# A change to a kernel

A Trainium2 kernel in Tile for eight cores. Each change is traced through the code before it is run; then its result is given, and at the end why.

## The inputs

From the reference program:

~~~python
D_MODEL = 2048
BATCH = 1
SEQ = 512
DEPTH = 1
MEM_LEN = 256
HEAD_DIM = 128
MOBA_HEADS = 8
MOBA_BLOCK = 256
MOBA_TOPK = 3
MOBA_Q_CHUNK = 16
DIL_CONFIGS = ((128, 1), (512, 4), (2048, 16))
DIL_HEADS_PER_GROUP = 4
MEM_HEADS = 4
MEM_HEAD_DIM = 256
ROPE_THETA = 10000.0
RMS_EPS = 1e-6
NEG = -1e30
N_BRANCH = 3
W_A = MOBA_HEADS * HEAD_DIM
W_B_QKV = len(DIL_CONFIGS) * DIL_HEADS_PER_GROUP * HEAD_DIM
W_B_OUT = DIL_HEADS_PER_GROUP * HEAD_DIM
W_M = MEM_HEADS * MEM_HEAD_DIM
IN_SPLITS = (W_A, W_A, W_A, W_A, W_B_QKV, W_B_QKV, W_B_QKV, W_B_OUT, W_M, W_M, N_BRANCH * D_MODEL)
IN_WIDTH = sum(IN_SPLITS)
kernel_name = "hybrid_moba_dilated_memory_gated"
_drawn_inputs = setup_float32
def setup_float32(seed: int = 0) -> dict:
    key = jax.random.key(0)
    ks = jax.random.split(key, 11)
    f32 = jnp.float32
    x = jax.random.normal(ks[0], (BATCH, SEQ, D_MODEL), f32)
    mem = jax.random.normal(ks[1], (BATCH, MEM_LEN, D_MODEL), f32)
    norm_in_g = 1.0 + 0.05 * jax.random.normal(ks[2], (DEPTH, D_MODEL), f32)
    norm_mem_g = 1.0 + 0.05 * jax.random.normal(ks[3], (D_MODEL,), f32)
    w_in = jax.random.normal(ks[4], (DEPTH, D_MODEL, IN_WIDTH), f32) * D_MODEL ** -0.5
    w_mem_kv = jax.random.normal(ks[5], (DEPTH, D_MODEL, 2 * W_M), f32) * D_MODEL ** -0.5
    w_proj_a = jax.random.normal(ks[6], (DEPTH, W_A, D_MODEL), f32) * W_A ** -0.5
    w_proj_b = jax.random.normal(ks[7], (DEPTH, W_B_OUT, D_MODEL), f32) * W_B_OUT ** -0.5
    w_proj_m = jax.random.normal(ks[8], (DEPTH, W_M, D_MODEL), f32) * W_M ** -0.5
    w_out = jax.random.normal(ks[9], (DEPTH, D_MODEL, D_MODEL), f32) * D_MODEL ** -0.5
    norm_final_g = 1.0 + 0.05 * jax.random.normal(ks[10], (D_MODEL,), f32)
    return {"x": x, "mem": mem, "norm_in_g": norm_in_g, "norm_mem_g": norm_mem_g,
            "w_in": w_in, "w_mem_kv": w_mem_kv, "w_proj_a": w_proj_a, "w_proj_b": w_proj_b,
            "w_proj_m": w_proj_m, "w_out": w_out, "norm_final_g": norm_final_g}
def setup_float32(seed=0):
    import zlib
    import numpy as np
    out = dict(_drawn_inputs(seed))
    spreads = {}
    factors = {'norm_in_g': 7.58, 'norm_mem_g': 8.0}
    for name, (base, spread) in spreads.items():
        noise = np.random.default_rng([zlib.crc32(name.encode()), seed]).standard_normal(out[name].shape)
        drawn = base * np.exp(spread * noise) if base else spread * noise
        out[name] = __import__('jax').numpy.asarray(drawn.astype(out[name].dtype))
    for name, factor in factors.items():
        out[name] = (out[name] * factor).astype(out[name].dtype)
    return out
def setup_inputs():
    return {k: jnp.asarray(v).astype(jnp.bfloat16) for k, v in setup_float32(0).items()}
~~~

## The kernel

This version passes the check below. Parts that the changes do not touch are left out, as marked.

~~~python
import numpy as np
import ml_dtypes
from concourse import bass, mybir
from concourse.libnrt import PhysicalAddress, get_dma_mask_from_physical, logical_to_physical_core_id
BF, F16, F32 = mybir.dt.bfloat16, mybir.dt.float16, mybir.dt.float32
AF = mybir.ActivationFunctionType
OP = mybir.AluOpType
AX = mybir.AxisListType
ALL8 = ("core_a", "core_b", "hbm")
P = 128
NK = 16
D = 2048
EPS = 1e-6
NEG = -1e30
QA, KA, VA, ZA, QB, KB, VB, ZB, QM, ZM, GT = (
    0, 1024, 2048, 3072, 4096, 5632, 7168, 8704, 9216, 10240, 11264)
def input_shard_spec():
    return {
        "w_proj_a": (None, None, ALL8),
        "w_proj_b": (None, None, ALL8),
# ... lines 21 to 26 stand in the diff
    pos = np.arange(512)
    seq = 2 * (pos % 256) + pos // 256
    half = 64
    inv = (np.float32(10000.0) ** (-np.arange(half, dtype=np.float32) / np.float32(half))).astype(np.float32)
    ang = (seq.astype(np.float32)[:, None] * inv[None, :]).astype(np.float32)
    cos = np.cos(ang).astype(np.float32).T
    sin = np.sin(ang).astype(np.float32).T
    rope = np.concatenate([np.concatenate([cos, cos], 0), np.concatenate([sin, sin], 0)], 1)
    perm = np.zeros((P, P), np.float32)
    for m in range(64):
        perm[m + 64, m] = -1.0
        perm[m, m + 64] = 1.0
    ident = np.eye(P, dtype=np.float32)
    s_q = seq.reshape(4, P)
    mask_a = np.zeros((P, 4, 512), np.float32)
    for qt in range(4):
        mask_a[:, qt, :] = np.where(seq[None, :] <= s_q[qt][:, None], 0.0, NEG)
    mask_b = np.zeros((2, P, 1536), np.float32)
    for par in range(2):
        own = 2 * np.arange(256) + par
        for t in range(2):
            sq = own[t * P:(t + 1) * P][:, None]
            allk = seq if t else np.concatenate([seq[0:128], seq[256:384]])
            ownk = own[: (t + 1) * P]
            parts = []
            for keys, win, dil in ((allk, 128, 1), (ownk, 512, 4), (ownk, 2048, 16)):
                dl = sq - keys[None, :]
# ... lines 54 to 62 left out
def kernel(tc, ins, outs):
    nc = tc.nc
    out = outs[0][0]
    x, mem, w = ins["x"][0], ins["mem"][0], ins["w_in"][0]
    rope_np, perm_np, ident_np, mask_a_np, mask_b_np = _tables()
    rope_d = nc.inline_tensor(rope_np, name="rope_tab")
    perm_d = nc.inline_tensor(perm_np, name="perm_tab")
    ma_d = nc.inline_tensor(mask_a_np, name="mask_a_tab")
    mb_d = nc.inline_tensor(mask_b_np, name="mask_b_tab")
    pid = nc.sync.partition_id()
    vpid = nc.vector.partition_id()
    vpar, vpair = vpid % 2, vpid // 2
    par = pid % 2
    pair = pid // 2
    c128 = lambda base: bass.ds(base + pid * P, P)
    h128 = lambda base: bass.ds(base + pair * P, P)
    groups = [list(range(8))]
    RW = 272
    with (
        tc.sbuf_pool(name="one", bufs=1) as one,
        tc.sbuf_pool(name="wp", bufs=8) as wpool,
        tc.sbuf_pool(name="wk", bufs=2) as wk,
        tc.psum_pool(name="ps", bufs=1) as ps,
    ):
        def acc(n=512):
# ... lines 88 to 119 stand in the diff
            nc.sync.dma_start(out=t[:], in_=src[:, :, sl])
            return t
# ... lines 122 to 127 stand in the diff
            nc.sync.dma_start(out=ropeo[:, i * 256:(i + 1) * 256],
                              in_=rope_d[:, bass.ds(i * 512 + par * 256, 256)])
        perm = one.tile([P, P], F16, name="perm")
        nc.sync.dma_start(out=perm[:], in_=perm_d[:, :])
        w_kb0 = load_w(wv, h128(KB))
        w_vb0 = load_w(wv, h128(VB))
        w_mkv = load_w(kvv, slice(0, 256), True)
        wx = one.tile([P, NK, 512], BF, name="wx", tag="xs")
        w_ka = load_at(wx[:, :, 0:128], c128(KA))
        rope_t = one.tile([P, 1024], F16, name="rope", tag="u10")
        nc.sync.dma_start(out=rope_t[:], in_=rope_d[:, :])
        w_qa = load_at(wx[:, :, 128:256], c128(QA))
        maska = one.tile([P, 4, 512], BF, name="maska", tag="u11")
        nc.sync.dma_start(out=maska[:], in_=ma_d[:, :].rearrange("p (q s) -> p q s", q=4))
        w_va = load_at(wx[:, :, 256:384], c128(VA))
        w_za = load_at(wx[:, :, 384:512], c128(ZA))
        w_kb1 = load_w(wv, h128(KB + 512))
        w_kb2 = load_w(wv, h128(KB + 1024))
        w_vb1 = load_w(wv, h128(VB + 512))
        w_vb2 = load_w(wv, h128(VB + 1024))
        w_qb = [load_w(wv, h128(QB + g * 512)) for g in range(3)]
        w_qm = load_w(wv, bass.ds(QM + pair * 256, 256), True)
        w_zb = load_w(wv, h128(ZB))
        w_zm = load_w(wv, bass.ds(ZM + pair * 256, 256), True)
        maskb = one.tile([P, 1536], BF, name="maskb")
        nc.sync.dma_start(out=maskb[:], in_=mb_d[bass.ds(par * P, P), :])
        wlate = one.tile([P, 32, 256], BF, name="wlate", tag="wg")
        wpa, wpm, wo = wlate[:, 0:8], wlate[:, 8:16], wlate[:, 16:32]
        wpb = one.tile([P, 4, 256], BF, name="wpb")
        for dst, nm in ((wpm, "w_proj_m"), (wpa, "w_proj_a"), (wpb[:], "w_proj_b")):
            nc.sync.dma_start(out=dst, in_=ins[nm][0].rearrange("(k p) c -> p k c", p=P))
        wgb = load_w(wv, bass.ds(GT + D + pid * 256, 256), True)
        nc.sync.dma_start(out=wo, in_=ins["w_out"][0].rearrange("(k p) c -> p k c", p=P))
        gf = one.tile([P, 256], BF, name="gf")
        nc.sync.dma_start(out=gf[:], in_=ins["norm_final_g"][:].unsqueeze(0).broadcast_to([P, 256]))
# ... lines 163 to 270 stand in the diff
            n = len(wts) * P
# ... lines 272 to 280 stand in the diff
            nc.scalar.copy(out=q16[:], in_=a[:, 0:n])
            rot = tp([P, n], F32)
            nc.tensor.matmul(rot[:], lhsT=perm[:], rhs=q16[:], start=True, stop=True)
            t1 = wk.tile([P, n], F16, name="t1", tag="t1")
            nc.vector.tensor_tensor(out=t1[:], in0=q16[:], in1=cs, op=OP.mult)
            t2 = wk.tile([P, n], F16, name="t2", tag="t2")
            nc.vector.tensor_tensor(out=t2[:], in0=rot[:], in1=sn, op=OP.mult)
            return nc.vector.tensor_tensor(out=dst, in0=t1[:], in1=t2[:], op=OP.add)
        def silu2(a, n, dst):
            t = wk.tile([P, n], F16, name="zt", tag="zt")
            nc.scalar.activation(out=t[:], in_=a[:, 0:n], func=AF.Tanh, scale=0.5)
            nc.vector.scalar_tensor_tensor(out=dst, in0=t[:], scalar=1.0, in1=a[:, 0:n], op0=OP.add, op1=OP.mult)
        def softmax(sm, n, mx, sc, tag="pj"):
            nb = wk.tile([P, 1], F32, name="nb", tag="nb", bufs=4)
            nc.vector.tensor_scalar(out=nb[:], in0=mx, scalar1=-sc, scalar2=None, op0=OP.mult)
            pr = wk.tile([P, n], F16, name="pr", tag=tag)
            l = wk.tile([P, 1], F32, name="l", tag="l", bufs=4)
            nc.scalar.activation(out=pr[:], in_=sm, func=AF.Exp, bias=nb[:], scale=sc, accum_out=l[:])
            rl = wk.tile([P, 1], F32, name="rl", tag="rl", bufs=4)
            nc.vector.reciprocal(out=rl[:], in_=l[:])
            nc.vector.tensor_scalar(out=pr[:], in0=pr[:], scalar1=rl[:], scalar2=None, op0=OP.mult)
            return pr
        def masked(sm, a, mask, mx):
            nc.vector.tensor_tensor_reduce(out=sm, in0=a, in1=mask, scale=1.0, scalar=-3e38,
                                           op0=OP.add, op1=OP.max, accum_out=mx)
        def transposed(pr, nblk, dst=None):
            if dst is None:
                pt = wk.tile([P, nblk, P], F16, name="pt", tag="pt")
                dst = pt[:]
            for g in range(0, nblk, 4):
                m = min(4, nblk - g)
                t_ps = tp([P, m, P], F16)
                for b in range(m):
                    nc.tensor.transpose(t_ps[:, b, :], pr[:, (g + b) * P:(g + b + 1) * P], idh[:])
                nc.vector.tensor_copy(out=dst[:, g:g + m, :], in_=t_ps[:])
            return dst
# ... lines 317 to 337 stand in the diff
        kv0 = one.tile([P, 2, 512], F16, name="kv0")
        yA = one.tile([P, 8, 512], BF, name="yA", tag="ms")
        with tc.collective(replica_groups=groups, shared_outs=[yM[:], yB[:], yA[:]], sems=3, stream="mid") as cc:
            def gather(i, dst, src, pat):
# ... lines 342 to 352 stand in the diff
                full = qt % 2 == 1
                n = 512 if full else 256
                a = acc()
                if full:
                    rhs, mk_ = ka[:], maska[:, qt, :]
                else:
                    rhs = ka[:].rearrange("p (r i) -> p r i", r=2)[:, :, 0:P]
                    mk_ = maska[:, qt, :].rearrange("p (r i) -> p r i", r=2)[:, :, 0:P]
                av = a[:, 0:n] if full else a[:, 0:n].rearrange("p (r i) -> p r i", r=2)
                nc.tensor.matmul(av, lhsT=qa[:, qt * P:(qt + 1) * P], rhs=rhs, start=True, stop=True)
                sm = wk.tile([P, n], F32, name="sm", tag="sm")
                mx = wk.tile([P, 1], F32, name="mx", tag="mx", bufs=4)
                masked(sm[:] if full else sm[:].rearrange("p (r i) -> p r i", r=2), av, mk_, mx[:])
                return softmax(sm[:], n, mx[:], sc)
            def a_out(qt, pr):
                tiles = [0, 1, 2, 3] if qt % 2 else [0, 2]
                pt = transposed(pr, len(tiles))
                for b, vt in enumerate(tiles):
# ... lines 371 to 398 stand in the diff
                mvt = one.tile([P, 2, 256], F16, name="mvt", tag="smkv")
                nc.vector.tensor_copy(out=mvt[:].rearrange("p e m -> p (e m)"), in_=mkva[:, bass.ds(vpair + 4, 1), :].rearrange("p o c -> p (o c)"))
                nc.vector.tensor_copy(out=kv0[:], in_=kv0a[:, bass.ds(vpair * 2, 2), :])
            mv_ps = tp([P, 2, 2, P], F16)
            for mt in range(2):
                for et in range(2):
                    nc.tensor.transpose(mv_ps[:, mt, et, :], mvt[:, et, mt * P:(mt + 1) * P], idh[:])
            mv = one.tile([P, 2, 256], F16, name="mv")
            nc.vector.tensor_copy(out=mv[:].rearrange("p t c -> p (t c)"), in_=mv_ps[:].rearrange("p t e c -> p (t e c)"))
            s_m = []
            for t in range(2):
                a = acc()
                for et in range(2):
                    nc.tensor.matmul(a[:, 0:256], lhsT=qmT[:, et, t * P:(t + 1) * P], rhs=mk[:, et, :],
                                     start=(et == 0), stop=(et == 1))
                s_m.append(a)
            ptm = one.tile([P, 2, 2, P], F16, name="ptm")
            pr_m = []
            for t in range(2):
                mx = wk.tile([P, 1], F32, name="mx", tag="mx", bufs=4)
                nc.vector.tensor_reduce(out=mx[:], in_=s_m[t][:, 0:256], axis=AX.X, op=OP.max)
                pr_m.append(softmax(s_m[t][:, 0:256], 256, mx[:], 1.0 / 16.0, "prm"))
            kb0 = kv0[:, :, 0:256]
            vb0 = lambda r, ih: kv0[:, r, 256 + ih * P:256 + (ih + 1) * P]
            s0 = acc()
            nc.tensor.matmul(s0[:, 0:256].rearrange("p (r i) -> p r i", r=2), lhsT=qb[0][:, 0:P],
                             rhs=kb0[:, :, 0:P], start=True, stop=True)
            nc.tensor.matmul(s0[:, 256:384], lhsT=qb[1][:, 0:P], rhs=kb1[:, 0:P], start=True, stop=True)
            nc.tensor.matmul(s0[:, 384:512], lhsT=qb[2][:, 0:P], rhs=kb2[:, 0:P], start=True, stop=True)
            s1a, s1b = acc(), acc()
            nc.tensor.matmul(s1a[:].rearrange("p (r i) -> p r i", r=2), lhsT=qb[0][:, P:256], rhs=kb0, start=True, stop=True)
            nc.tensor.matmul(s1b[:, 0:256], lhsT=qb[1][:, P:256], rhs=kb1[:], start=True, stop=True)
            nc.tensor.matmul(s1b[:, 256:512], lhsT=qb[2][:, P:256], rhs=kb2[:], start=True, stop=True)
            sm0 = wk.tile([P, 512], F32, name="sm0", tag="sm")
            mx0 = wk.tile([P, 1], F32, name="mx", tag="mx", bufs=4)
            masked(sm0[:], s0[:], maskb[:, 0:512], mx0[:])
            pr0 = softmax(sm0[:], 512, mx0[:], sc)
            sm1 = wpool.tile([P, 1024], F32, name="sm1", tag="w", bufs=7)
            m2 = wk.tile([P, 2], F32, name="m2", tag="m2")
            masked(sm1[:, 0:512], s1a[:], maskb[:, 512:1024], m2[:, 0:1])
            masked(sm1[:, 512:1024], s1b[:], maskb[:, 1024:1536], m2[:, 1:2])
            mx1 = wk.tile([P, 1], F32, name="mx", tag="mx", bufs=4)
# ... lines 441 to 447 stand in the diff
            for et in range(2):
                a = acc()
                for mt in range(2):
                    nc.tensor.matmul(a[:, 0:256], lhsT=mv[:, mt, et * P:(et + 1) * P],
                                     rhs=ptm[:, mt, :, :].rearrange("p t q -> p (t q)"), start=(mt == 0), stop=(mt == 1))
# ... lines 453 to 459 stand in the diff
                    vts = [vb0(0, 0), vb0(1, 0), vg[:, 0, 0:P], vg[:, 0, P:]]
                else:
                    vts = [vb0(r, ih) for r in range(2) for ih in range(2)]
                    vts += [vg[:, 0, 0:P], vg[:, 1, 0:P], vg[:, 0, P:], vg[:, 1, P:]]
                pt = transposed(pr, len(vts))
                for b, vt in enumerate(vts):
                    nc.tensor.matmul(yb_ps[:, t * P:(t + 1) * P], lhsT=vt, rhs=pt[:, b, :],
                                     start=(b == 0), stop=(b == len(vts) - 1))
            def proj_am(hf, dt):
                a = acc()
                dsl = slice(dt * P, (dt + 1) * P)
                for j in range(8):
                    nc.tensor.matmul(a[:, 256:512], lhsT=wpm[:, j, dsl], rhs=yM[:, (j // 2) * 2 + hf, j % 2, :],
                                     start=(j == 0), stop=(j == 7))
                for j in range(8):
                    nc.tensor.matmul(a[:, 0:256], lhsT=wpa[:, j, dsl], rhs=yA[:, j, hf * 256:(hf + 1) * 256],
                                     start=(j == 0), stop=(j == 7))
                u = one.tile([P, 2, 256], F32, name=f"u{hf}{dt}", tag=f"u{hf}{dt}")
                for br, o in ((0, 0), (2, 1)):
                    nc.vector.scalar_tensor_tensor(out=u[:, o, :], in0=tgt[:, br, dt, hf * 256:(hf + 1) * 256], scalar=1.0,
                                                   in1=a[:, o * 256:(o + 1) * 256], op0=OP.add, op1=OP.mult)
# ... lines 481 to 487 stand in the diff
            b_out(1, pr1)
            yb = one.tile([P, 256], BF, name="yb")
            nc.vector.tensor_tensor(out=yb[:], in0=yb_ps[:, 0:256], in1=zbt[:], op=OP.mult)
# ... lines 491 to 497 stand in the diff
                masks = [get_dma_mask_from_physical(c, chip[0]) for c in chip]
# ... lines 499 to 505 stand in the diff
        with tc.issue_after(gate_b(1).ins):
            warm = wk.tile([P, 1], F32, name="warm", tag="sf")
            nc.scalar.activation(out=warm[:], in_=epst[:], func=AF.Sqrt)
# ... lines 509 to 515 stand in the diff
                for dt in range(2):
                    a = acc()
                    for j in range(4):
                        nc.tensor.matmul(a[:, 0:256], lhsT=wpb[:, j, dt * P:(dt + 1) * P],
                                         rhs=yB[:, 2 * j + hf, :], start=(j == 0), stop=(j == 3))
                    tb = wk.tile([P, 256], F32, name="tb", tag="q16")
                    nc.vector.scalar_tensor_tensor(out=tb[:], in0=tgt[:, 1, dt, hf * 256:(hf + 1) * 256], scalar=1.0,
                                                   in1=a[:, 0:256], op0=OP.add, op1=OP.mult)
                    nc.vector.tensor_tensor(out=mg[:, :, dt, :], in0=us[dt][:, 0, :].rearrange("p (t q) -> p t q", t=2),
                                            in1=tb[:].rearrange("p (t q) -> p t q", t=2), op=OP.add)
                for ih in range(2):
                    t = 2 * hf + ih
                    gather(4 + t, mallt[:, t], mg[:, ih].rearrange("p d q -> p (d q)"), "R p q -> S p R q")
            late2 = tc.manual_schedule(engines={mybir.EngineType.DVE, mybir.EngineType.Activation})
            late2.__enter__()
            def x_new(t):
                a = acc()
                for j in range(8):
                    for dt in range(2):
                        nc.tensor.matmul(a[:, 0:256], lhsT=mallt[:, t, j, dt * P:(dt + 1) * P], rhs=wo[:, 2 * j + dt, :],
                                         start=(dt == 0 and j == 0), stop=(dt == 1 and j == 7))
                xn = wk.tile([P, 256], F32, name="xn", tag="t1")
                nc.vector.scalar_tensor_tensor(out=xn[:], in0=a[:, 0:256], scalar=0.25, in1=xres[:, t, :], op0=OP.mult, op1=OP.add)
                snd = rcvt[:, t, 0, :]
# ... lines 540 to 546 stand in the diff
                nc.vector.tensor_reduce(out=ssf[:], in_=rcv[:, :, 128:129].rearrange("p r o -> p (r o)"), axis=AX.X, op=OP.add)
                sf = wk.tile([P, 1], F32, name="sf", tag="sf")
                nc.scalar.activation(out=sf[:], in_=ssf[:], func=AF.Sqrt, bias=epst[:], scale=1.0 / D)
                rf = wk.tile([P, 1], F32, name="rf", tag="rf")
                nc.vector.reciprocal(out=rf[:], in_=sf[:])
                ot = wpool.tile([P, 8, 256], BF, name="ot", tag="w", bufs=7)
                step = 8 if t < 3 else 4
                for lo in range(0, 8, step):
                    hi = lo + step
                    nc.vector.tensor_scalar(out=ot[:, lo:hi], in0=rcv[:, lo:hi, 0:128].bitcast(BF), scalar1=rf[:],
                                            scalar2=None, op0=OP.mult)
                    with tc.If(pid == 0):
                        nc.sync.dma_start(out=ov[t // 2, t % 2, :, lo * 256:hi * 256],
                                          in_=ot[:, lo:hi].rearrange("p r c -> p (r c)"))
            for t in range(3):
                x_new(t)
            finish(0)
            x_new(3)
            for t in range(1, 4):
                finish(t)
            late2.__exit__(None, None, None)
        late.__exit__(None, None, None)
~~~

## The check

Each version is built for the chip and then run in the instruction-level simulator with its race detector on. The run must end, and the outputs must be finite and agree with the reference within bounds. A version can fail by a data race, a semaphore race, a deadlock, NaN or inf, wrong values, a read of memory that it has not written, or a refusal by the build. The simulator fills memory that was never written with NaN and refuses most reads of bytes that still belong to an earlier tile. Tile gives a tile its slot at its first write; tiles of one tag take their slots in the order in which the code first writes them, while other ready work may be reordered; a deadlock over slots is found when the kernel is built.

## Change 1, to the kernel above

~~~diff
--- before.py
+++ after.py
@@ -21,6 +21,7 @@
         "w_proj_m": (None, None, ALL8),
         "w_out": (None, None, ALL8),
         "w_mem_kv": (None, None, ALL8),
+        "mem": (None, ALL8, None),
         "norm_final_g": (ALL8,),
     }
 def _tables():
@@ -88,32 +89,27 @@
             return ps.tile([P, n], F32, name="acc", tag="acc", bufs=6)
         def tp(shape, dt):
             return ps.tile(shape, dt, name="tp", tag="tp", bufs=2)
+        fr = one.tile([P, 4096], BF, name="fr", tag="ms")
+        xt, mt = fr[:, 0:1024], fr[:, 1024:1536]
+        xv = x.rearrange("(ih p two) d -> p two ih d", two=2, p=P)
+        xr = x.rearrange("(i two) (h c) -> two h i c", two=2, h=2)
+        wv = w.rearrange("(k p) c -> p k c", p=P)
+        for h in range(2):
+            nc.sync.dma_start(out=xt[h * 64:(h + 1) * 64, :],
+                              in_=xr[bass.ds(pid // 4, 1), h, bass.ds((pid % 4) * 64, 64), :].rearrange("o i c -> (o i) c"))
+        for q in range(4):
+            nc.scalar.dma_start(out=mt[q * 32:(q + 1) * 32, :], in_=mem[:, q * 512:(q + 1) * 512])
         gmat = one.tile([32, P], BF, name="gmat")
         nc.scalar.dma_start(out=gmat[0:16, :], in_=ins["norm_in_g"][0].rearrange("(k p) -> k p", p=P))
         nc.scalar.dma_start(out=gmat[16:32, :], in_=ins["norm_mem_g"][:].rearrange("(k p) -> k p", p=P))
-        xs = one.tile([P, 4, D], BF, name="xs", tag="xs")
-        wg = one.tile([P, NK, 2, 256], BF, name="wg", tag="wg")
-        xv = x.rearrange("(ih p two) d -> p two ih d", two=2, p=P)
-        wv = w.rearrange("(k p) c -> p k c", p=P)
-        def load_x(t, k0, k1):
-            nc.sync.dma_start(out=xs[:, t, k0 * P:k1 * P], in_=xv[:, t // 2, t % 2, k0 * P:k1 * P])
-        def load_wg(k0, k1):
+        wg = one.tile([P, 4, 2, 4, 256], BF, name="wg", tag="wg")
+        wgv = w.rearrange("(h c a p) n -> p c h a n", h=2, c=4, a=2)
+        def load_wg(c):
             for i, br in ((0, 0), (1, 2)):
-                nc.sync.dma_start(out=wg[:, k0:k1, i, :], in_=wv[:, k0:k1, bass.ds(GT + br * D + pid * 256, 256)])
-        load_x(0, 0, 8)
-        load_x(0, 8, 16)
-        load_x(1, 0, 8)
-        load_wg(0, 2)
-        load_x(1, 8, 16)
-        load_wg(2, 4)
-        load_wg(4, 8)
-        load_wg(8, 12)
-        load_wg(12, 16)
-        for t in (2, 3):
-            load_x(t, 0, 8)
-            load_x(t, 8, 16)
-        ms = one.tile([P, 2, D], BF, name="ms", tag="ms")
-        nc.sync.dma_start(out=ms[:], in_=mem.rearrange("(t p) d -> p t d", p=P))
+                nc.sync.dma_start(out=wg[:, c, i].rearrange("p (h a) n -> p h a n", h=2),
+                                  in_=wgv[:, c, :, :, bass.ds(GT + br * D + pid * 256, 256)])
+        load_wg(0)
+        load_wg(1)
         def load_w(src, sl, wide=False):
             n = 256 if wide else P
             t = wpool.tile([P, NK, n], BF, name="w2" if wide else "w", tag="w2" if wide else "w", bufs=2 if wide else 7)
@@ -122,6 +118,110 @@
         def load_at(dst, sl):
             nc.sync.dma_start(out=dst, in_=wv[:, :, sl])
             return dst
+        epst = one.tile([P, 1], F32, name="epst")
+        nc.gpsimd.memset(epst[:], EPS)
+        warm0 = one.tile([P, 1], F32, name="warm0")
+        nc.scalar.activation(out=warm0[:], in_=epst[:], func=AF.Sqrt)
+        onh = one.tile([P, 512], F16, name="onh")
+        nc.gpsimd.memset(onh[:], 1.0)
+        idh = one.tile([P, P], F16, name="idh")
+        nc.gpsimd.affine_select(out=idh[:], in_=onh[:, 0:P], pattern=[[1, P]], compare_op=OP.is_equal, fill=0.0,
+                                base=0, channel_multiplier=-1)
+        sum2 = one.tile([P, 2, 64], F32, name="sum2")
+        sum4 = one.tile([P, 4, 32], F32, name="sum4")
+        hT = one.tile([P, 4, 8, 256], F16, name="hT", tag="hT")
+        mT = one.tile([P, 8, 512], F16, name="mT", tag="mT")
+        hO = one.tile([P, 4, 4, 256], F16, name="hO")
+        mkva = one.tile([P, 8, 512], F16, name="mkva")
+        kv0a = one.tile([P, 8, 512], F16, name="kv0a", tag="kv0a")
+        ks = [2 * c + a + 8 * h for c in range(4) for a in range(2) for h in range(2)]
+        slot = lambda k: ((k % 8) // 2, (k % 2) * 2 + k // 8)
+        def hk(k, r0=0, r1=8):
+            c, f = slot(k)
+            return hT[:, c, r0:r1, f * 64:(f + 1) * 64]
+        def hok(k):
+            c, f = slot(k)
+            return hO[:, c, f, :]
+        def mk_(k):
+            o = (k % 4) * 4 + k // 4
+            return mT[:, :, o * 32:(o + 1) * 32]
+        early = tc.collective(replica_groups=groups, shared_outs=[hT[:], mT[:], kv0a[:], mkva[:]], sems=7, stream="early")
+        cc = early.__enter__()
+        front = tc.manual_schedule(engines={mybir.EngineType.PE, mybir.EngineType.DVE, mybir.EngineType.Activation})
+        front.__enter__()
+        rouse = acc()
+        def warm_pe(n):
+            for _ in range(n):
+                nc.tensor.matmul(rouse[:], lhsT=onh[:, 0:P], rhs=onh[:], start=True, stop=True)
+        warm_pe(3)
+        gps = tp([P, 32], F32)
+        nc.tensor.matmul(gps[:], lhsT=gmat[:], rhs=idh[0:32, 0:32], start=True, stop=True)
+        gcol = one.tile([P, 32], F32, name="gcol")
+        for b in range(2):
+            nc.vector.tensor_tensor(out=sum2[:, b, :], in0=idh[:, 0:64], in1=idh[:, 64:128], op=OP.add)
+        for b in range(4):
+            nc.vector.tensor_tensor(out=sum4[:, b, :], in0=sum2[:, 0, 0:32], in1=sum2[:, 0, 32:64], op=OP.add)
+        ss = one.tile([P, 4], F32, name="ss")
+        xn16, mn16 = xt.bitcast(F16), mt.bitcast(F16)
+        xsend, msend = fr[:, 2048:3072].bitcast(F16), fr[:, 3072:3584].bitcast(F16)
+        def sq(src, o, eng):
+            junk = wk.tile([P, 512], BF, name="junk", tag="pj")
+            n = src.shape[1]
+            if eng is nc.scalar:
+                nc.scalar.activation(out=junk[:, 0:n], in_=src, func=AF.Square, accum_out=ss[:, o:o + 1])
+            else:
+                nc.vector.tensor_tensor_reduce(out=junk[:, 0:n], in0=src, in1=src, scale=1.0, scalar=0.0,
+                                               op0=OP.mult, op1=OP.add, accum_out=ss[:, o:o + 1])
+        def rstd_of(m, o):
+            t_ps = tp([P, 1], F32)
+            for i in range(2):
+                nc.tensor.matmul(t_ps[:], lhsT=m[:].rearrange("p b j -> p (b j)"), rhs=ss[:, o + i:o + i + 1],
+                                 start=(i == 0), stop=(i == 1))
+            v = wk.tile([P, 1], F32, name="rsv", tag="rsv")
+            nc.scalar.activation(out=v[:], in_=t_ps[:], func=AF.Sqrt, bias=epst[:], scale=1.0 / D)
+            r = wk.tile([P, 1], F32, name="rsr", tag="rsr")
+            nc.vector.reciprocal(out=r[:], in_=v[:])
+            return r
+        def scale_rows(dst, src, r):
+            nc.vector.tensor_scalar(out=dst, in0=src, scalar1=r[:], scalar2=None, op0=OP.mult)
+        sq(mt[:, 0:256], 2, nc.scalar)
+        sq(mt[:, 256:512], 3, nc.vector)
+        nc.scalar.copy(out=gcol[:], in_=gps[:])
+        rmem = rstd_of(sum4, 2)
+        warm_pe(3)
+        scale_rows(mn16, mt, rmem)
+        sq(xt[:, 0:512], 0, nc.scalar)
+        sq(xt[:, 512:1024], 1, nc.vector)
+        rx = rstd_of(sum2, 0)
+        x_ps = [tp([P, 2, P], F16), tp([P, 2, P], F16)] + [acc()[:].bitcast(F16)[:, 0:256].rearrange("p (a q) -> p a q", a=2) for _ in range(2)]
+        m_ps = acc()[:].bitcast(F16)[:, 0:512].rearrange("p (b q) -> p b q", b=4)
+        gx = gcol[:, 0:16].rearrange("p (h c a) -> p c a h", h=2, c=4)
+        gm = gcol[:, 16:32].rearrange("p (q b) -> p b q", q=4)
+        for c in range(4):
+            sl = slice(c * 256, (c + 1) * 256)
+            scale_rows(xn16[:, sl], xt[:, sl], rx)
+        for c in range(4):
+            for a in range(2):
+                lo = c * 256 + a * P
+                nc.tensor.transpose(x_ps[c][:, a, :], xn16[:, lo:lo + P], idh[:])
+        for b in range(4):
+            nc.tensor.transpose(m_ps[:, b, :], mn16[:, b * P:(b + 1) * P], idh[:])
+        for c in range(4):
+            dst = xsend[:, c * 256:(c + 1) * 256]
+            last = nc.vector.tensor_tensor(out=dst.rearrange("p (a h j) -> p a h j", a=2, h=2),
+                                           in0=x_ps[c][:].rearrange("p a (h j) -> p a h j", h=2),
+                                           in1=gx[:, c].unsqueeze(3).broadcast_to([P, 2, 2, 64]), op=OP.mult)
+            inc = cc.remote_dma_broadcast_einops(hT[:, c], dst, remote_sem=cc.sems[c], repeat="R p f -> S p R f")
+        nc.vector.tensor_tensor(out=msend.rearrange("p (b q j) -> p b q j", b=4, q=4),
+                                in0=m_ps.rearrange("p b (q j) -> p b q j", q=4),
+                                in1=gm.unsqueeze(3).broadcast_to([P, 4, 4, 32]), op=OP.mult)
+        inc = cc.remote_dma_broadcast_einops(mT[:], msend, remote_sem=cc.sems[4], repeat="R p f -> S p R f")
+        for c in range(4):
+            cc.wait_inc(cc.sems[c], inc, acquire=[hT[:, c]])
+        cc.wait_inc(cc.sems[4], inc, acquire=[mT[:]])
+        with tc.issue_after(last.ins):
+            load_wg(2)
+        load_wg(3)
         kvv = ins["w_mem_kv"][0].rearrange("(k p) c -> p k c", p=P)
         ropeo = one.tile([P, 512], F16, name="ropeo")
         for i in range(2):
@@ -163,108 +263,31 @@
         xres = one.tile([P, 4, 256], BF, name="xres")
         for pr in range(2):
             nc.sync.dma_start(out=xres[:, 2 * pr:2 * pr + 2, :], in_=xv[:, pr, :, bass.ds(pid * 256, 256)])
-        epst = one.tile([P, 1], F32, name="epst")
-        nc.gpsimd.memset(epst[:], EPS)
-        warm0 = one.tile([P, 1], F32, name="warm0")
-        nc.scalar.activation(out=warm0[:], in_=epst[:], func=AF.Sqrt)
-        onh = one.tile([P, P], F16, name="onh")
-        nc.gpsimd.memset(onh[:], 1.0)
-        idh = one.tile([P, P], F16, name="idh")
-        nc.gpsimd.affine_select(out=idh[:], in_=onh[:], pattern=[[1, P]], compare_op=OP.is_equal, fill=0.0,
-                                base=0, channel_multiplier=-1)
-        gps = tp([P, 32], F32)
-        nc.tensor.matmul(gps[:], lhsT=gmat[:], rhs=idh[0:32, 0:32], start=True, stop=True)
-        gcol = one.tile([P, 32], F32, name="gcol")
-        nc.scalar.copy(out=gcol[:], in_=gps[:])
-        def rstd_of(ssum, n):
-            v = wk.tile([P, n], F32, name="rsv", tag="rsv")
-            nc.scalar.activation(out=v[:], in_=ssum, func=AF.Sqrt, bias=epst[:], scale=1.0 / D)
-            r = wk.tile([P, n], F32, name="rsr", tag="rsr")
-            nc.vector.reciprocal(out=r[:], in_=v[:])
-            return r
-        hT = one.tile([P, NK, 512], F16, name="hT", tag="hT")
-        hO = one.tile([P, NK, 256], F16, name="hO")
-        ssx = one.tile([P, 4, 4], F32, name="ssx")
-        mT = one.tile([P, NK, 256], F16, name="mT", tag="mT")
-        xn16 = xs[:].bitcast(F16)
-        mn = ms[:].bitcast(F16)
+        warm_pe(8)
         gacc = [acc() for _ in range(4)]
-        def row_stats(src, tiles, ss):
-            for t in tiles:
-                for c in range(4):
-                    seg = src[:, t, c * 512:(c + 1) * 512]
-                    dst = ss[:, t - tiles[0], c:c + 1]
-                    junk = wk.tile([P, 512], BF, name="junk", tag="pj")
-                    if c % 2 == 0:
-                        nc.scalar.activation(out=junk[:], in_=seg, func=AF.Square, accum_out=dst)
-                    else:
-                        nc.vector.tensor_tensor_reduce(out=junk[:], in0=seg, in1=seg, scale=1.0, scalar=0.0,
-                                                       op0=OP.mult, op1=OP.add, accum_out=dst)
-            n = len(tiles)
-            sr = wk.tile([P, n], F32, name="sr", tag="sr")
-            nc.vector.tensor_reduce(out=sr[:], in_=ss, axis=AX.X, op=OP.add)
-            return rstd_of(sr[:], n)
-        def scale_rows(src, dst, tiles, r, c):
-            lo = c * 512
-            for t in tiles:
-                nc.vector.tensor_scalar(out=dst[:, t, lo:lo + 512], in0=src[:, t, lo:lo + 512],
-                                        scalar1=r[:, t - tiles[0]:t - tiles[0] + 1], scalar2=None, op0=OP.mult)
-        alt = [0]
-        def to_T(src, tiles, ks, dst, g0):
-            n = len(tiles)
-            alt[0] += 1
-            if alt[0] % 2:
-                t_ps = acc()[:].bitcast(F16)[:, 0:512].rearrange("p (a t q) -> p a t q", a=4 // n, t=n)
-            else:
-                t_ps = tp([P, 4 // n, n, P], F16)[:]
-            for i, k in enumerate(ks):
-                for j, t in enumerate(tiles):
-                    nc.tensor.transpose(t_ps[:, i, j, :], src[:, t, k * P:(k + 1) * P], idh[:])
-            for i, k in enumerate(ks):
-                v = t_ps[:, i].rearrange("p t q -> p (t q)")
-                if i % 2:
-                    nc.scalar.mul(out=dst[:, k, :], in_=v, mul=gcol[:, g0 + k:g0 + k + 1])
-                else:
-                    nc.vector.tensor_scalar(out=dst[:, k, :], in0=v, scalar1=gcol[:, g0 + k:g0 + k + 1],
-                                            scalar2=None, op0=OP.mult)
-        def gates(tiles, ks):
-            sl = slice(tiles[0] * P, (tiles[-1] + 1) * P)
-            for kk in ks:
-                for i in range(2):
-                    for dt in range(2):
-                        nc.tensor.matmul(gacc[i * 2 + dt][:, sl], lhsT=wg[:, kk, i, dt * P:(dt + 1) * P],
-                                         rhs=hT[:, kk, sl], start=(kk == 0), stop=(kk == NK - 1))
-        steps = []
-        for tiles in ((0,), (1,), (2, 3)):
-            m = 4 // len(tiles)
-            steps += [(tiles, list(range(k, k + m))) for k in range(0, NK, m)]
-        rx = {}
-        def bring(i):
-            tiles, ks = steps[i]
-            if ks[0] == 0:
-                rx[tiles] = row_stats(xs, tiles, ssx[:, tiles[0]:tiles[-1] + 1, :])
-            if ks[0] % 4 == 0:
-                scale_rows(xs, xn16, tiles, rx[tiles], ks[0] // 4)
-            to_T(xn16, tiles, ks, hT[:, :, tiles[0] * P:(tiles[-1] + 1) * P], 0)
-        bring(0)
-        bring(1)
-        for i, st in enumerate(steps):
-            if i + 2 < len(steps):
-                bring(i + 2)
-            gates(*st)
-        ssm = one.tile([P, 2, 4], F32, name="ssm")
-        rm = row_stats(ms, (0, 1), ssm[:])
+        for k in ks:
+            c, f = slot(k)
+            fw = (k // 8) * 2 + k % 2
+            for i in range(2):
+                for dt in range(2):
+                    nc.tensor.matmul(gacc[i * 2 + dt][:].rearrange("p (r j) -> p r j", r=8),
+                                     lhsT=wg[:, c, i, fw, dt * P:(dt + 1) * P], rhs=hk(k),
+                                     start=(k == ks[0]), stop=(k == ks[-1]))
+        front.__exit__(None, None, None)
         for c in range(4):
-            scale_rows(ms, mn, (0, 1), rm, c)
-        for q in range(4):
-            nc.vector.tensor_copy(out=hO[:, 4 * q:4 * q + 4, :], in_=hT[:, 4 * q:4 * q + 4, bass.ds(vpar * 256, 256)])
+            nc.vector.tensor_copy(out=hO[:, c].rearrange("p f (r j) -> p r f j", r=4),
+                                  in_=hT[:, c, bass.ds(vpar * 4, 4), :].rearrange("p r (f j) -> p r f j", f=4))
         tgt = one.tile([P, 3, 2, 512], F16, name="tgt")
         for j in range(4):
             nc.scalar.activation(out=tgt[:, 2 * (j // 2), j % 2, :], in_=gacc[j][:], func=AF.Tanh, scale=0.5)
         def proj(wt, rhs, n):
             a = acc()
-            for k in range(NK):
-                nc.tensor.matmul(a[:, 0:n], lhsT=wt[:, k, :], rhs=rhs[:, k, :], start=(k == 0), stop=(k == NK - 1))
+            for k in ks:
+                r = rhs(k)
+                o = a[:, 0:n]
+                if len(r.shape) == 3:
+                    o = o.rearrange("p (r j) -> p r j", r=r.shape[1])
+                nc.tensor.matmul(o, lhsT=wt[:, k, :], rhs=r, start=(k == ks[0]), stop=(k == ks[-1]))
             return a
         def proj_v(wts, lhs, ts):
             a = acc()
@@ -272,9 +295,9 @@
             for i, t in enumerate(ts):
                 for j, wt in enumerate(wts):
                     o = i * n + j * P
-                    for k in range(NK):
-                        nc.tensor.matmul(a[:, o:o + P], lhsT=lhs[:, k, t * P:(t + 1) * P], rhs=wt[:, k, :],
-                                         start=(k == 0), stop=(k == NK - 1))
+                    for k in ks:
+                        nc.tensor.matmul(a[:, o:o + P], lhsT=lhs(k, t), rhs=wt[:, k, :],
+                                         start=(k == ks[0]), stop=(k == ks[-1]))
             return a
         def roped(a, n, cs, sn, dst):
             q16 = wk.tile([P, n], F16, name="q16", tag="q16")
@@ -317,21 +340,18 @@
         sc = float(P) ** -0.5
         cosf, sinf = rope_t[:, 0:512], rope_t[:, 512:1024]
         coso, sino = ropeo[:, 0:256], ropeo[:, 256:512]
-        mkva = one.tile([P, 8, 512], F16, name="mkva")
-        kv0a = one.tile([P, 8, 512], F16, name="kv0a", tag="kv0a")
-        with tc.collective(replica_groups=groups, shared_outs=[kv0a[:], mkva[:]], sems=2, stream="early") as cc:
-            skv0 = one.tile([P, 512], F16, name="skv0", tag="skv0")
-            roped(proj(w_kb0, hO, 256), 256, coso, sino, skv0[:, 0:256])
-            nc.scalar.copy(out=skv0[:, 256:512], in_=proj_v([w_vb0], hO, (0, 1))[:, 0:256])
-            inc = cc.remote_dma_broadcast_einops(kv0a[:], skv0[:], remote_sem=cc.sems[0], repeat="R p c -> S p R c")
-            cc.wait_inc(cc.sems[0], inc, acquire=[kv0a[:]])
-            for k in range(0, NK, 2):
-                to_T(mn, (0, 1), [k, k + 1], mT, 16)
-            smkv = one.tile([P, 512], F16, name="smkv", tag="smkv")
-            for et in range(2):
-                nc.scalar.copy(out=smkv[:, et * 256:(et + 1) * 256], in_=proj(w_mkv[:, :, et * P:(et + 1) * P], mT, 256)[:, 0:256])
-            inc = cc.remote_dma_broadcast_einops(mkva[:], smkv[:], remote_sem=cc.sems[1], repeat="R p c -> S p R c")
-            cc.wait_inc(cc.sems[1], inc, acquire=[mkva[:]])
+        ho_t = lambda k, t: hok(k)[:, t * P:(t + 1) * P]
+        skv0 = one.tile([P, 512], F16, name="skv0", tag="skv0")
+        roped(proj(w_kb0, hok, 256), 256, coso, sino, skv0[:, 0:256])
+        nc.scalar.copy(out=skv0[:, 256:512], in_=proj_v([w_vb0], ho_t, (0, 1))[:, 0:256])
+        inc = cc.remote_dma_broadcast_einops(kv0a[:], skv0[:], remote_sem=cc.sems[5], repeat="R p c -> S p R c")
+        cc.wait_inc(cc.sems[5], inc, acquire=[kv0a[:]])
+        smkv = one.tile([P, 512], F16, name="smkv", tag="smkv")
+        for et in range(2):
+            nc.scalar.copy(out=smkv[:, et * 256:(et + 1) * 256], in_=proj(w_mkv[:, :, et * P:(et + 1) * P], mk_, 256)[:, 0:256])
+        inc = cc.remote_dma_broadcast_einops(mkva[:], smkv[:], remote_sem=cc.sems[6], repeat="R p c -> S p R c")
+        cc.wait_inc(cc.sems[6], inc, acquire=[mkva[:]])
+        early.__exit__(None, None, None)
         zmt = one.tile([P, 2, 256], F32, name="zmt", tag="u00")
         yM = one.tile([P, 8, 2, 256], BF, name="yM", tag="mT")
         yB = one.tile([P, 8, 256], BF, name="yB")
@@ -342,11 +362,11 @@
                 inc = cc.remote_dma_broadcast_einops(dst, src, remote_sem=cc.sems[i], repeat=pat)
                 cc.wait_inc(cc.sems[i], inc, acquire=[dst])
             ka = one.tile([P, 512], F16, name="ka")
-            roped(proj(w_ka, hT, 512), 512, cosf, sinf, ka[:])
+            roped(proj(w_ka, hk, 512), 512, cosf, sinf, ka[:])
             qa = one.tile([P, 512], F16, name="qa")
-            roped(proj(w_qa, hT, 512), 512, cosf, sinf, qa[:])
+            roped(proj(w_qa, hk, 512), 512, cosf, sinf, qa[:])
             va = one.tile([P, 4, P], F16, name="va")
-            nc.scalar.copy(out=va[:].rearrange("p t c -> p (t c)"), in_=proj_v([w_va], hT, range(4))[:])
+            nc.scalar.copy(out=va[:].rearrange("p t c -> p (t c)"), in_=proj_v([w_va], lambda k, t: hk(k, 2 * t, 2 * t + 2), range(4))[:])
             zat = one.tile([P, 512], F32, name="zat", tag="u01")
             yacc = acc()
             def a_scores(qt):
@@ -371,28 +391,28 @@
                     nc.tensor.matmul(yacc[:, qt * P:(qt + 1) * P], lhsT=va[:, vt, :], rhs=pt[:, b, :],
                                      start=(b == 0), stop=(b == len(tiles) - 1))
             prs = [a_scores(0), a_scores(1)]
-            silu2(proj(w_za, hT, 512), 512, zat[:])
+            silu2(proj(w_za, hk, 512), 512, zat[:])
             a_out(0, prs[0])
             prs.append(a_scores(2))
             a_out(1, prs[1])
             prs.append(a_scores(3))
             kb1 = one.tile([P, 256], F16, name="kb1")
-            roped(proj(w_kb1, hO, 256), 256, coso, sino, kb1[:])
+            roped(proj(w_kb1, hok, 256), 256, coso, sino, kb1[:])
             a_out(2, prs[2])
             kb2 = one.tile([P, 256], F16, name="kb2")
-            roped(proj(w_kb2, hO, 256), 256, coso, sino, kb2[:])
+            roped(proj(w_kb2, hok, 256), 256, coso, sino, kb2[:])
             a_out(3, prs[3])
             ya = one.tile([P, 512], BF, name="ya")
             nc.vector.tensor_tensor(out=ya[:], in0=yacc[:], in1=zat[:], op=OP.mult)
             gather(1, yA[:], ya[:], "R p q -> S p R q")
             vg = one.tile([P, 2, 256], F16, name="vg")
-            nc.scalar.copy(out=vg[:].rearrange("p t c -> p (t c)"), in_=proj_v([w_vb1, w_vb2], hO, (0, 1))[:])
+            nc.scalar.copy(out=vg[:].rearrange("p t c -> p (t c)"), in_=proj_v([w_vb1, w_vb2], ho_t, (0, 1))[:])
             qb = [one.tile([P, 256], F16, name=f"qb{g}") for g in range(3)]
             for g in range(3):
-                after = roped(proj(w_qb[g], hO, 256), 256, coso, sino, qb[g][:])
+                after = roped(proj(w_qb[g], hok, 256), 256, coso, sino, qb[g][:])
             qmT = one.tile([P, 2, 256], F16, name="qmT")
             for et in range(2):
-                nc.scalar.copy(out=qmT[:, et, :], in_=proj(w_qm[:, :, et * P:(et + 1) * P], hO, 256)[:, 0:256])
+                nc.scalar.copy(out=qmT[:, et, :], in_=proj(w_qm[:, :, et * P:(et + 1) * P], hok, 256)[:, 0:256])
             with tc.issue_after(after.ins):
                 mk = one.tile([P, 2, 256], F16, name="mk", tag="skv0")
                 nc.vector.tensor_copy(out=mk[:].rearrange("p e m -> p (e m)"), in_=mkva[:, bass.ds(vpair, 1), :].rearrange("p o c -> p (o c)"))
@@ -441,7 +461,7 @@
             nc.vector.tensor_tensor(out=mx1[:], in0=m2[:, 0:1], in1=m2[:, 1:2], op=OP.max)
             pr1 = softmax(sm1[:], 1024, mx1[:], sc)
             for et in range(2):
-                silu2(proj(w_zm[:, :, et * P:(et + 1) * P], hO, 256), 256, zmt[:, et, :])
+                silu2(proj(w_zm[:, :, et * P:(et + 1) * P], hok, 256), 256, zmt[:, et, :])
             for t in range(2):
                 transposed(pr_m[t], 2, ptm[:, :, t, :])
             ym = one.tile([P, 2, 256], BF, name="ym")
@@ -453,7 +473,7 @@
                 nc.vector.tensor_tensor(out=ym[:, et, :], in0=a[:, 0:256], in1=zmt[:, et, :], op=OP.mult)
             gather(0, yM[:], ym[:], "R p e q -> S p R e q")
             zbt = one.tile([P, 256], F32, name="zbt")
-            silu2(proj(w_zb, hO, 256), 256, zbt[:])
+            silu2(proj(w_zb, hok, 256), 256, zbt[:])
             yb_ps = acc()
             def b_out(t, pr):
                 if t == 0:
@@ -481,7 +501,7 @@
                 nc.vector.tensor_tensor(out=u[:, 0, :], in0=u[:, 0, :], in1=u[:, 1, :], op=OP.add)
                 return u
             def gate_b(dt):
-                a = proj(wgb[:, :, dt * P:(dt + 1) * P], hT, 512)
+                a = proj(wgb[:, :, dt * P:(dt + 1) * P], hk, 512)
                 return nc.scalar.activation(out=tgt[:, 1, dt, :], in_=a[:], func=AF.Tanh, scale=0.5)
             gate_b(0)
             b_out(0, pr0)
@@ -491,7 +511,7 @@
             late = tc.manual_schedule(engines={mybir.EngineType.Pool})
             late.__enter__()
             gather(2, yB[:], yb[:], "R p q -> S p R q")
-        def to_rank0(cc, sem, rcv):
+        def to_rank0(cc, sem, done, rcv):
             for arm in tc.SwitchCoreId([mybir.EngineType.Pool]):
                 rank = arm.logical % 8
                 chip = [logical_to_physical_core_id(arm.logical - rank + r, arm.node_id_4) for r in range(8)]
@@ -499,7 +519,8 @@
                 pa0 = PhysicalAddress.from_phys(chip[0], node_id=arm.node_id_4)
                 if rank:
                     cc.remote_dma(rcv[:, rank, :], rcv[:, 0, :], remote_sem=sem, pid=pa0.pnc, routing_id=pa0.rid,
-                                  dma_engine_mask=masks[rank])
+                                  dma_engine_mask=masks[rank], local_sem=done)
+                    cc.wait_inc(done, bin(masks[rank]).count("1"), acquire_for_writing=[rcv[:, 0, :]], block_collective=True)
                 else:
                     cc.wait_inc(sem, sum(bin(m).count("1") for m in masks[1:]), acquire=[rcv])
         ov = out.rearrange("(ih p two) d -> two ih p d", two=2, p=P)
@@ -509,7 +530,7 @@
         mallt = one.tile([P, 4, 8, 256], BF, name="mallt", tag="xs")
         rcvt = one.tile([P, 4, 8, RW // 2], F32, name="rcvt", tag="hT")
         nc.gpsimd.memset(rcvt[:], 0.0)
-        with tc.collective(replica_groups=groups, shared_outs=[mallt[:], rcvt[:]], sems=8, stream="late") as cc:
+        with tc.collective(replica_groups=groups, shared_outs=[mallt[:], rcvt[:]], sems=12, stream="late") as cc:
             for hf in range(2):
                 us = [proj_am(hf, dt) for dt in range(2)]
                 mg = wk.tile([P, 2, 2, P], BF, name="mg", tag="mg")
@@ -540,7 +561,7 @@
                 junk2 = wk.tile([P, 256], BF, name="junk2", tag="zt")
                 nc.scalar.activation(out=junk2[:], in_=xn[:], func=AF.Square, accum_out=snd[:, 128:129])
                 nc.vector.tensor_tensor(out=snd[:, 0:128].bitcast(BF), in0=xn[:], in1=gf[:], op=OP.mult)
-                to_rank0(cc, cc.sems[t], rcvt[:, t])
+                to_rank0(cc, cc.sems[t], cc.sems[8 + t], rcvt[:, t])
             def finish(t):
                 rcv = rcvt[:, t]
                 ssf = wk.tile([P, 1], F32, name="ssf", tag="ssf")
~~~

### Trace

1. The diff in order.
   - Spec: `mem` is sharded over eight cores on rows (32 each).
   - Front: `xs`/`ms` become `fr` [P,4096] in tag `ms`. `wg` becomes [P,4,2,4,256].
   - New `onh` [P,512], `sum2`, `sum4`, `ss`. `hT` is [P,4,8,256], `mT` [P,8,512], `hO` [P,4,4,256].
   - The `early` collective now has seven semaphores, and sends normalized, transposed slices to all cores.
   - Gates, `proj` and `proj_v` use index functions `hk`, `hok`, `mk_`.
   - `kv0a`/`mkva` move to sems 5 and 6.
   - `to_rank0` gets `local_sem=done` and a wait. The late collective has twelve semaphores.

2. Which rows does each core load? `xr[pid // 4, h, (pid % 4) * 64 ...]` gives core R parity R//4 and rows i from (R%4)·64. Position = 256·parity + i = 64R + j. Core 0 holds 0..63, core 5 holds 320..383, core 7 holds 448..511. So `hT[:, c, R, f*64+j]` read with r outer gives positions in order, as `"p (r j) -> p r j"` with r=8 expects.

3. Feature indices of x. Partition h·64+j, column c·256+a·128+p is feature (8h+2c+a)·128+p, so k=8h+2c+a. `slot(k)` returns c=(k%8)//2 and f=(k%2)*2+k//8 = 2a+h. `xsend` is laid out `(a h j)`, the same f.
   - k=0: (0,0). k=9: h=1, c=0, a=1, f=3. k=15: (3,3).
   - The gain `gx` splits 16 as `(h c a)`, in the same order.
   - Weights: `wgv` splits as `(h c a p)`, and `fw = (k // 8) * 2 + k % 2` = 2h+a matches `(h a)`. For k=9 fw=3, agreeing.

4. Feature indices of mem. Partition q·32+j, column b·128+p is k=4q+b. `msend` uses `(b q j)`, and `mk_` uses o=(k%4)*4+k//4 = 4b+q. For k=6: q=1, b=2, o=9. `gm` is `(q b) -> p b q`, consistent. The column order of mem across ranks could only permute memory keys, and keys and values carry the same permutation, so the softmax sum is unaffected.

5. Are the row sums right, with a row split over partitions? `sum2[p,b,j]` is `idh[:,0:64]+idh[:,64:128]`, one where p%64=j, written for b=0,1. The matmul gives output m the sum over p with p%64=m%64, both halves of a row. `sum4` adds columns 0:32 and 32:64 and gives p%32=j, all four quarters. Columns `ss[:,o]` and `ss[:,o+1]` accumulate with start at i=0 and stop at i=1. With scale 1/D and `epst`, this is the full row mean. `ss` columns 2,3 are written by the mem squares and 0,1 by the x squares, before each `rstd_of`.

6. PSUM slots. `acc` has six: `rouse`, `x_ps[2]`, `x_ps[3]`, `m_ps` take four, then `gacc` needs four. Two are free, and the others come from the first tiles. `rouse` last appears in `warm_pe(8)`, before the gate matmuls on the same queue. The `x_ps` tiles end at the DVE multiplies, which depend on transposes and on the `gcol` copy, all already issued. No cycle.
   - `tp` has two: `gps`, the mem `t_ps`, the x `t_ps`, then `x_ps[0]`, `x_ps[1]`. `gps` is freed by `nc.scalar.copy(out=gcol...)`, traced on ACT before the mem Sqrt. The mem `t_ps` is freed by that Sqrt, the x one by the x Sqrt. `x_ps[1]` waits only on these, and its transposes come after.

7. Engine order in `front`. ACT: mem square, `gcol` copy, Sqrt, x square, Sqrt. DVE: sums, mem square, reciprocal, scale, x square, reciprocal, scales, four multiplies, mem multiply. PE: warm, gain, rms, warm, rms, transposes, warm, gates. Each item needs only earlier ones, DMA, or Pool's memset and select. The gates need `hT` waits and `load_wg(2)`, `load_wg(3)`; these are SP DMAs ahead of every tag-limited `load_w`. `issue_after` ties only instructions on `last`'s engine, so the SP load is untouched by it. No hang follows.

8. Operands. The multiplies read one PSUM input and one SBUF input; the Trainium skill's PSUM page allows a VectorE instruction only one PSUM input. Output goes to SBUF. F16 transposes write unit-step runs of 128, whole pairs as that page requires. Each transpose group lies in its own bank. The `hO` copy reads [P,4,4,64], parity rows `vpar*4`..+4. Is that the own parity? `vpar` = pid%2 selected `vpar*256` before; R//4=vpar covers exactly those positions. `hok(k)` is then contiguous 256.
   - `lhsT` in `proj_v` is `hk(k, 2t, 2t+2)`, [P,2,64], 128 columns, positions 128t..128t+127. Right.

9. Semaphores. Five broadcasts use sems 0–4, then 5 and 6; seven allotted, none reused. All five waits use the last `inc`. Could the counts differ? Each call broadcasts a 128-partition tile from each of eight cores; the printed code does not show that size enters. The definition is not printed, so this remains a small doubt. Each wait acquires its own part: `hT[:, c]` or `mT`.

10. Reuse of `fr`. Scaling is in place over identical bytes (`xn16` over `xt`, 2-byte each). Sends leave from columns 2048..3583, untouched by later writes until `yA` takes tag `ms`. Local completion of a broadcast is the collective's own bookkeeping; `skv0` then `mk` in one tag relies on the same tracking, but its code is not printed.

11. `to_rank0`: sems t (0..3), gathers 4+t (4..7), `done` 8..11: twelve, distinct. The non-root wait counts bits of `masks[rank]`, the same mask the transfer uses. Rank 0 takes the other arm and waits on what others send. Rank 0's count is unchanged.

12. Space in bytes per partition, from the printed tiles.
   - `one`: the large tags `ms` 8192, `wg` 16384, `xs` 16384, `hT` 17408 (from `rcvt`), `mT`, `hO`, `mkva`, `kv0a` 8192 each, with the rest, come to 140768.
   - `wpool`: 28672+16384 = 45056. `wk`: about 24450 with the 32-byte padding.
   - Total about 210270 against about 208 KiB. Growth is about 1.7 KiB: `onh` +768, `sum2` and `sum4` 512 each, less small statistics. It fits by roughly 2.6 KB.

13. Names. The function `mk_` is used in `smkv`'s projection; inside `a_scores` `mk_` is assigned and so local. `ks` is not rebound. `cc` of `early` is used through sem 6 before `early.__exit__`. `gmat`, `idh`, `gcol`, `epst` are written before reads.

14. Weighing: no index, slot or count was found to disagree. The riskiest new access is the gates' read of `hT[:, c]` filled by other cores. It is closed by `cc.wait_inc(cc.sems[c], inc, acquire=[hT[:, c]])`, with the shared `inc` and the tight space as residual doubts. The forecast is a pass.

Verdict before the run: it passes the check (chance of passing: 76 in 100).

### Result

The version was refused by the build.

~~~text
AssertionError: matmul: the stationary operand (lhsT) lowers to [[8192, 128], [256, 2], [1, 64]], which must be a [K, M] pattern with exactly one free dimension (got 3 dims including the partition dim); slice or rearrange lhsT so its free dims merge (the compiler back end: "RHS AP can only have one free dimension")
~~~

## Trying a fix

The message rejects a stationary operand `[[8192, 128], [256, 2], [1, 64]]`. One partition of `hT` holds 4·8·256 = 8192 elements, one core's block 256, one feature run 64. That is `hk(k, 2 * t, 2 * t + 2)`, handed to `proj_v` as `lhs(k, t)` for `va`. Before the change the token tile was 128 adjacent columns of `hT[:, k, :]`; the new layout puts the two runs of 64 positions 256 elements apart, and no rearrange merges them. Step 8 counted only 128 columns. Moving operands keep `hk` legally, and `ho_t` is contiguous. The repair here keeps `hk` off the stationary side. A regrouped copy of `hT` needs 16384 bytes, which step 12's total does not leave. So `w_va` becomes stationary, and `transposed` turns the F16 result into `va`, in the existing tag `q16`.

~~~diff
--- before.py
+++ after.py
@@ -367,5 +367,7 @@
             roped(proj(w_qa, hk, 512), 512, cosf, sinf, qa[:])
             va = one.tile([P, 4, P], F16, name="va")
-            nc.scalar.copy(out=va[:].rearrange("p t c -> p (t c)"), in_=proj_v([w_va], lambda k, t: hk(k, 2 * t, 2 * t + 2), range(4))[:])
+            vat = wk.tile([P, 512], F16, name="vat", tag="q16")
+            nc.scalar.copy(out=vat[:], in_=proj(w_va, hk, 512)[:])
+            transposed(vat, 4, va[:])
             zat = one.tile([P, 512], F32, name="zat", tag="u01")
             yacc = acc()
~~~

`proj` uses `hk` only as the moving operand, the form that `ka` and `qa` already pass through. Block t of `vat` transposes into positions 128t to 128t+127 of `va`, with the single F16 rounding unchanged. Tag `q16` already holds 1024 bytes, so the space total stays; one `acc` and one `tp` slot are taken briefly. The refusal may have hidden a later fault in space, in the semaphore counts or in `to_rank0`, which holds the chance down. Chance of passing: 72 in 100.

The patched version was refused by the build.

~~~text
ValueError: Unable to balance aps with more than 3 dims for APs wg_120 and w_in with shapes [128, 4, 1, 256] and [128, 2, 2, 256]; aps [[8192, 128], [256, 4], [1, 1], [1, 256]] and [[17408, 128], [17825792, 2], [2228224, 2], [1, 256]]
Generated at kernel.py:109
ant_traceback:   File "test.py", line 546, in test_kernel
_ret = kernel(tc, ins, outs)
File "kernel.py", line 111, in kernel
load_wg(0)
File "kernel.py", line 109, in load_wg
nc.sync.dma_start(out=wg[:, c, i].rearrange("p (h a) n -> p h a n", h=2),
I-121:  SP DMACopy out=[sym_ap(wg_120), R64[SP_bcreg0_lo:SP_bcreg0_hi]] in=[sym_ap(w_in), R64[SP_bcreg0_lo:SP_bcreg0_hi]] queue=qSPDynamicHW mode=Copy oob_is_err=True cce_op=AluOpType.bypass single_packet=False ant_dge_precooked=False  update:S[DMAHW7_88]+=16 layer=timed_kernel
~~~

### A second try, on top of the first

The first fault is gone: the refusal of `lhsT` no longer shows, and another one that it hid now does. The message names `load_wg`. Its destination is `[[8192, 128], [256, 4], [1, 1], [1, 256]]`, its source in `w_in` `[[17408, 128], [17825792, 2], [2228224, 2], [1, 256]]`. With a row of 17408, h steps 1024 rows (17825792) and a steps 128 rows (2228224). Two steps of a do not make one of h, so the source keeps four dims, and the build balances at most three. The change's `wgv[:, c, :, :, ...]` set this off; the old `wv[:, k0:k1, ...]` had one row step. Steps 3 and 7 checked only its order and values. The repair gives each DMA one h. Slots 2h and 2h+1 then receive a = 0 and 1, as `fw` reads them, so neither layout nor index functions change. The other printed loads step rows evenly.

~~~diff
--- before.py
+++ after.py
@@ -107,6 +107,7 @@
         def load_wg(c):
             for i, br in ((0, 0), (1, 2)):
-                nc.sync.dma_start(out=wg[:, c, i].rearrange("p (h a) n -> p h a n", h=2),
-                                  in_=wgv[:, c, :, :, bass.ds(GT + br * D + pid * 256, 256)])
+                for h in range(2):
+                    nc.sync.dma_start(out=wg[:, c, i, 2 * h:2 * h + 2, :],
+                                      in_=wgv[:, c, h, :, bass.ds(GT + br * D + pid * 256, 256)])
         load_wg(0)
         load_wg(1)
~~~

Each load is now partitions, two row groups and 256 columns on both sides: three dims, disjoint destinations, together covering all four slots of `wg[:, c, i]`. There are sixteen such loads instead of eight, and no tile or collective semaphore is added. The risk lies in what the check had not yet reached: the shared `inc` of five waits, the remote sends and the new `done` waits. None was found wrong, yet two faults have already been hidden. Chance of passing: 68 in 100.

The patched version passed the check.

The run confirms both patches together: the refusals are gone, the later parts build, and the outputs agree (not run on a chip). They cure both faults and keep the layout. They give up a direct `va` projection, adding four transposes and a vector copy, and split eight gate loads into sixteen. No printed place needs the same repair. "Step 8 counted only 128 columns" is false: it also checked "positions 128t..128t+127".

## Why change 1 failed

Two rules decide the case, and both come from the build's messages. Outside `perf_mode=DoubleRow`, a matmul's stationary operand must have exactly one free dimension after merging. Two free dims that each count more than one merge only when the outer step equals the inner step times the inner count. The moving operand may keep two, as `kb0[:, :, 0:P]` in the passing kernel shows.

Before the change `hT[:, k, t * P:(t + 1) * P]` was one contiguous run, so the first rule was met. `ho_t` still meets it, since `hO` holds 256 contiguous positions for each feature tile.

The second rule concerns the DMA: its access patterns must balance in at most three dims, partitions included. The old gate load took a range of k from `wv`, which gave partitions, one even row step and the columns. The new `wgv` splits k into h, c and a, and a fixed c leaves h and a as separate dims. With h fixed as well, the source is again partitions, one row step and the columns.

On a chip. The build refuses this version, so no program exists and nothing reaches a chip.

The trace in hindsight. Step 8 went wrong. It reached the very operand, "`hk(k, 2t, 2t+2)`, [P,2,64], 128 columns", and closed it with "Right". It assumed that any pattern with 128 columns is a legal stationary operand. The printed matmuls of the kernel before the change have their two-free-dim patterns in `rhs` or the output, and one contiguous run in each `lhsT`; that comparison would have raised the question.

The second fault passed through steps 3 and 7. Step 3 proved that `(h a)` and `fw` agree, and step 7 placed the loads in the queue, but neither wrote out the source's steps. With c fixed, a steps one block of 128 rows and h steps eight, so the two cannot be one dim. Step 14's "no index, slot or count was found to disagree" left both patterns unjudged.

Step 9's doubt about the shared `inc` closes: each of the eight senders of a `repeat=` push adds 2 to every receiver's semaphore (twice that for a Shared destination), and all five destinations are SBUF tiles, none of them Shared, so the five counts agree. The space estimate in step 12 is not contradicted by the patched version, which adds no new tag.

To carry over. When a layout change splits a formerly contiguous buffer or index, write out the step and count of every operand that reads it. For each `lhsT` check that the free dims merge into one, separately from `rhs`; for each DMA check that both sides come down to at most three dims.
